# A change to a kernel

A Trainium2 kernel in Tile for eight cores. Each change is traced through the code before it is run; then its result is given, and at the end why.

## The inputs

From the reference program:

~~~python
D_MODEL = 2048
BATCH = 1
SEQ = 256
DEPTH = 1
MIX_WIDTH = D_MODEL
POOL_WIDTH = MIX_WIDTH // 2
POOL_WINDOWS = (2, 4, 8, 16)
POOL_GROUPS = len(POOL_WINDOWS)
POOL_GROUP_DIM = POOL_WIDTH // POOL_GROUPS
NSA_HEADS = 16
NSA_HEAD_DIM = (MIX_WIDTH - POOL_WIDTH) // NSA_HEADS
NSA_KV_GROUPS = 4
NSA_Q_PER_KV = NSA_HEADS // NSA_KV_GROUPS
KV_WIDTH = NSA_KV_GROUPS * NSA_HEAD_DIM
N_BRANCH = 3
CMP_BLOCK = 32
CMP_STRIDE = 16
CMP_HIDDEN = 256
SEL_BLOCK = 64
N_SEL = 8
WINDOW = 512
Q_BLOCK = 128
FORCE_SCORE = 1e4
IN_SPLITS = (POOL_WIDTH, NSA_HEADS * NSA_HEAD_DIM) + (KV_WIDTH,) * 6 + (NSA_HEADS * N_BRANCH,)
IN_WIDTH = sum(IN_SPLITS)
REL_BUCKETS = 32
REL_MAX_DIST = 128
PEER_HEADS = 8
PEER_N_KEYS = 128
PEER_N_EXPERTS = PEER_N_KEYS * PEER_N_KEYS
PEER_QUERY_DIM = 256
PEER_TOPK = 16
PEER_CHUNK = 128
PLE_DIM = 256
RMS_EPS = 1e-6
NEG_INF = -1e30
kernel_name = 'hybrid_pool_nsa_peer_block'
~~~

The reference program's inputs, by name, type and shape, before any split over the cores:

~~~text
x: bfloat16 [1, 256, 2048]
p: bfloat16 [1, 1, 256, 256]
rel_bias: bfloat16 [32, 16]
mix_norm_w: bfloat16 [1, 2048]
w_in: bfloat16 [1, 2048, 3632]
q_norm_w: bfloat16 [1, 64]
k_norm_w: bfloat16 [1, 64]
cmp_k_pos: bfloat16 [1, 32, 64]
cmp_k_w1: bfloat16 [1, 2048, 256]
cmp_k_b1: bfloat16 [1, 256]
cmp_k_w2: bfloat16 [1, 256, 64]
cmp_v_pos: bfloat16 [1, 32, 64]
cmp_v_w1: bfloat16 [1, 2048, 256]
cmp_v_b1: bfloat16 [1, 256]
cmp_v_w2: bfloat16 [1, 256, 64]
pool_w: bfloat16 [1, 4, 256, 256]
pool_scale: bfloat16 [1, 1024]
w_out: bfloat16 [1, 2048, 2048]
ffn_norm_w: bfloat16 [1, 2048]
peer_w_q: bfloat16 [1, 2048, 2048]
peer_sub_keys: bfloat16 [1, 8, 2, 128, 128]
peer_u: bfloat16 [1, 16384, 2048]
peer_v: bfloat16 [1, 16384, 2048]
ple_norm_w: bfloat16 [1, 2048]
ple_w_gate: bfloat16 [1, 2048, 2048]
ple_w_proj: bfloat16 [1, 256, 2048]
~~~

## The kernel

This version passes the check below.

~~~python
import math
import numpy as np
import concourse.bass as bass
import concourse.tile as tile
from concourse import mybir
BF = mybir.dt.bfloat16
F16 = mybir.dt.float16
F32 = mybir.dt.float32
U32 = mybir.dt.uint32
U16 = mybir.dt.uint16
ALU = mybir.AluOpType
ACTF = mybir.ActivationFunctionType
AX = mybir.AxisListType
G8 = [list(range(8))]
C8 = ("core_a", "core_b", "hbm")
EPS = 1e-6
FS = 1.0 / 16
PS = 1.0 / 64
def input_shard_spec():
    return {
        "rel_bias": (None, C8),
        "pool_w": (None, ("core_a", "core_b"), None, "hbm"),
        "pool_scale": (None, C8),
        "w_out": (None, None, C8),
        "cmp_k_pos": (None, "hbm", None),
        "cmp_v_pos": (None, "hbm", None),
        "cmp_k_w1": (None, "hbm", None),
        "cmp_v_w1": (None, "hbm", None),
        "peer_w_q": (None, None, C8),
        "peer_sub_keys": (None, C8, None, None, None),
        "peer_u": (None, C8, None),
        "peer_v": (None, C8, None),
        "ple_w_gate": (None, None, C8),
        "ple_w_proj": (None, None, C8),
    }
def _consts():
    idn = np.eye(128, dtype=np.float32)
    flip = idn[::-1].copy()
    sel = np.zeros((128, 2, 64), np.float32)
    for a in range(2):
        for n in range(64):
            sel[2 * n + a, a, n] = 1.0
    m = np.arange(512)
    rel = 256 - m
    r = np.maximum(rel, 0)
    logr = np.log(np.maximum(r, 1).astype(np.float32) / 16).astype(np.float32)
    large = 16 + (logr / np.float32(math.log(8.0)) * 16).astype(np.int32)
    bk = np.where(r < 16, r, np.minimum(large, 31))
    oh = np.zeros((33, 512), np.float32)
    for j in range(512):
        oh[bk[j] if rel[j] >= 0 else 32, j] = 1.0
    band = np.zeros((4, 256, 256), np.float32)
    for g, w in enumerate((2, 4, 8, 16)):
        for t in range(256):
            lo = max(t + 1 - w, 0)
            band[g, lo : t + 1, t] = 1.0 / (t + 1 - lo)
            band[g, t, t] -= 1.0
    return idn, flip, sel, oh, band
def kernel(tc, ins, outs):
    body(tc, ins, outs)
def body(tc, ins, outs, tap=None):
    nc = tc.nc
    if tap is None:
        tap = lambda name, ap: None
    out = outs[0][0]
    class Seq:
        def __init__(self, eng):
            self._eng = eng
        def __getattr__(self, name):
            f = getattr(self._eng, name)
            def call(*a, **k):
                r = f(*a, **k)
                tc.keep_in_program_order(r)
                return r
            return call
    V, S, T, P, Q = Seq(nc.vector), Seq(nc.scalar), Seq(nc.tensor), Seq(nc.gpsimd), Seq(nc.sync)
    idn, flip, sel, oh, band = _consts()
    import ml_dtypes
    bf = ml_dtypes.bfloat16
    iota = np.broadcast_to(np.arange(128, dtype=np.float32), (128, 128))
    u16 = lambda a, dt: np.ascontiguousarray(a.astype(dt)).view(np.uint16)
    c_all = nc.inline_tensor(
        np.concatenate(
            [
                u16(idn, bf),
                u16(flip, bf),
                u16(idn, np.float16),
                u16(np.ones((128, 128)), np.float16),
                u16(iota, np.float16),
                u16(sel.reshape(128, 128), np.float16),
            ],
            1,
        ),
        name="c_all",
    )
    c_id = nc.inline_tensor(idn.astype(bf), name="c_id")
    c_oh = nc.inline_tensor(oh.astype(bf), name="c_oh")
    c_band = nc.inline_tensor(band.astype(np.float16), name="c_band")
    pid_s = nc.sync.partition_id()
    pid_v = nc.vector.partition_id()
    pid_a = nc.scalar.partition_id()
    grp_s = pid_s // 2
    grp_v = pid_v // 2
    grp_a = pid_a // 2
    half_v = pid_v % 2
    dq = Q
    def after(inst, other):
        tc.add_manual_dep(
            inst.ins,
            other.ins.name,
            mybir.DependencyInfo(mybir.DependencyClass.Sync, mybir.DependencyReason.DATA),
            reason="turns on the DMA engines",
        )
        return inst
    ctx = []
    def enter(cm):
        v = cm.__enter__()
        ctx.append(cm)
        return v
    k0 = enter(tc.sbuf_pool(name="k0", bufs=1))
    rg = enter(tc.sbuf_pool(name="rg", bufs=1))
    ps = enter(tc.psum_pool(name="ps", bufs=1))
    SL = 4096
    def acc(shape, dt=F32, name="acc"):
        return ps.tile(shape, dt, name=name, tag="acc", bufs=2)
    def pst(shape, dt=F32, name="put"):
        return ps.tile(shape, dt, name=name, tag="ut", bufs=2)
    def ptr(shape, dt, name="ptr"):
        return ps.tile(shape, dt, name=name, tag="tr", bufs=2)
    def psm(shape, dt=F32, name="psm"):
        return ps.tile(shape, dt, name=name, tag="sm", bufs=2)
    def kt(shape, dt, name, **kw):
        return k0.tile(shape, dt, name=name, **kw)
    def rt(shape, dt, name, off):
        return rg.tile(shape, dt, name=name, offset=off * SL)
    class Coll:
        def __init__(self, shared, n):
            self.cm = tc.collective(replica_groups=G8, shared_outs=shared, sems=n)
            self.cc = self.cm.__enter__()
            self.k = 0
        def send(self, dst, src, **kw):
            sem = self.cc.sems[self.k]
            self.k += 1
            inc = self.cc.remote_dma_broadcast_einops(dst, src, remote_sem=sem, **kw)
            self.cc.wait_inc(sem, inc, acquire=[dst])
        def gather2(self, dsts, srcs, whole):
            sem = self.cc.sems[self.k]
            self.k += 1
            incs = []
            def part(z):
                incs.append(
                    self.cc.remote_dma_broadcast_einops(
                        dsts[z], srcs[z], remote_sem=sem, repeat="R p f -> S p R f"
                    )
                )
                if len(incs) == len(dsts):
                    self.cc.wait_inc(sem, sum(incs), acquire=[whole])
            return part
        def gather(self, dst, src):
            self.send(dst, src, repeat="R p f -> S p R f")
        def alltoall(self, dst, src):
            self.send(dst, src, rearrange="R p S f -> S p R f")
        def close(self):
            self.cm.__exit__(None, None, None)
    x_nat = rt([128, 2, 2048], BF, "x_nat", 4)
    call = kt([128, 768], U16, "call")
    mixw_n = kt([16, 128], BF, "mixw_n")
    NP = 326
    w_in = rt([128, 16, NP], BF, "w_in", 8)
    w_us = rt([128, 16, 256], BF, "w_us", 2)
    w_in_d = ins["w_in"][0].rearrange("(k p) c -> p k c", p=128)
    rb = kt([33, 2], BF, "rb")
    c_ohs = kt([33, 512], BF, "c_ohs")
    aq = S
    wz = kt([128, 128], BF, "wz")
    identb = kt([128, 128], BF, "identb")
    V.memset(wz[:], 0.0)
    V.memset(rb[32:33, :], -1e30)
    tiny = kt([128, 1], F32, "tiny")
    tiny2 = kt([128, 1], F32, "tiny2")
    V.memset(tiny[:], 0.0)
    dq.dma_start(out=mixw_n[:], in_=ins["mix_norm_w"][0].rearrange("(k p) -> k p", p=128))
    dq.dma_start(out=identb[:], in_=c_id[:, :])
    for i in range(2):
        dq.dma_start(out=x_nat[:, i, :], in_=ins["x"][0, 128 * i : 128 * i + 128, :])
    S.activation(tiny2[:], tiny[:], ACTF.Square)
    for q in range(4):
        dq.dma_start(
            out=w_in[:, 4 * q : 4 * q + 4, :],
            in_=w_in_d[:, 4 * q : 4 * q + 4, bass.ds(pid_s * NP + 1024, NP)],
        )
    def load_us(q):
        return dq.dma_start(
            out=w_us[:, 8 * q : 8 * q + 8, :], in_=w_in_d[:, 8 * q : 8 * q + 8, bass.ds(grp_s * 256, 256)]
        )
    load_us(0)
    P.dma_start(out=rb[0:32, :], in_=ins["rel_bias"][:, :])
    P.dma_start(out=c_ohs[:], in_=c_oh[:, :])
    P.dma_start(out=call[:], in_=c_all[:, :])
    qkw = kt([64, 2], BF, "qkw")
    P.dma_start(out=qkw[:, 0:1], in_=ins["q_norm_w"][0].rearrange("(p o) -> p o", o=1))
    P.dma_start(out=qkw[:, 1:2], in_=ins["k_norm_w"][0].rearrange("(p o) -> p o", o=1))
    identb = identb[:]
    flipb = call[:, 128:256].bitcast(BF)
    ident, ones16, iota16 = (call[:, 128 * z : 128 * z + 128].bitcast(F16) for z in (2, 3, 4))
    selm = call[:, 640:768].bitcast(F16).rearrange("p (a n) -> p a n", a=2)
    pos_n = []
    for z, kv in enumerate(("k", "v")):
        pn = kt([16, 64], BF, "pos" + kv)
        P.dma_start(out=pn[:], in_=ins["cmp_%s_pos" % kv][0])
        pos_n.append(pn)
    b1t = []
    for z, kv in enumerate(("k", "v")):
        bt = kt([128, 2], BF, "b1" + kv)
        P.dma_start(out=bt[:], in_=ins["cmp_%s_b1" % kv][0].rearrange("(m p) -> p m", p=128))
        b1t.append(bt)
    w1 = []
    for z, kv in enumerate(("k", "v")):
        w1.append(rt([128, 8, 256], BF, "w1" + kv, 12 + z))
    def load_w1(z):
        return dq.dma_start(
            out=w1[z][:], in_=ins["cmp_%s_w1" % "kv"[z]][0].rearrange("(m p) c -> p m c", p=128)
        )
    xc = kt([128, 2, 256], BF, "xc")
    fw_b = kt([128, 2], BF, "fw_b")
    pw_b = kt([128, 2], BF, "pw_b")
    sk_nat = kt([128, 2, 128], BF, "sk_nat")
    u_d, v_d = ins["peer_u"][0], ins["peer_v"][0]
    un, uT, vt, vq = {}, {}, {}, {}
    def load_u(j):
        un[j] = kt([128, 2048], BF, "un%d" % j, tag="un", bufs=3)
        return dq.dma_start(out=un[j][:], in_=u_d[j * 128 : (j + 1) * 128, :])
    def load_v(j):
        vt[j] = rt([128, 2048], BF, "vt%d" % j, 16 + j if j < 6 else j - 6)
        vq[j] = dq.dma_start(out=vt[j][:], in_=v_d[j * 128 : (j + 1) * 128, :])
        if j >= 2:
            after(vq[j], vq[j - 2])
    PR = [rt([128, 8, NP], F16, "PR%d" % i, 16 + 2 * i) for i in range(2)]
    poR = kt([128, 8, 256], F16, "poR")
    atR = [kt([128, 8, 128], F16, "atR%d" % i) for i in range(2)]
    x1R = [kt([128, 8, 256], F16, "x1R%d" % i) for i in range(2)]
    ssR = [kt([128, 8, 1], F32, "ssR%d" % i) for i in range(2)]
    rm = [kt([128, 8, 48], F16, "rm%d" % i) for i in range(2)]
    Wr = [kt([128, 8, 256], F16, "Wr%d" % i) for i in range(2)]
    hR = rt([128, 8, 60], F16, "hR", 14)
    c1 = Coll([t[:] for t in PR + [hR, poR] + atR + x1R + ssR + rm + Wr], 16)
    mhalf = kt([128, 16], F32, "mhalf")
    V.memset(mhalf[:], -0.5)
    onesf = kt([128, 1], F32, "onesf")
    V.memset(onesf[:], 1.0)
    def rsqrt_mean(dst, ssq, n, scale, shape, name):
        t = kt(shape, F32, name + "_t")
        c2 = 1.0 / (scale * scale)
        V.tensor_scalar(out=t[:], in0=ssq, scalar1=c2 / n, scalar2=EPS * c2, op0=ALU.mult, op1=ALU.add)
        P.tensor_tensor(out=dst, in0=t[:], in1=mhalf[0 : shape[0], 0 : int(np.prod(shape[1:]))], op=ALU.pow)
    ssq0 = kt([128, 2], F32, "ssq0")
    junk = rt([128, 2048], BF, "junk", 0)
    rstd0 = kt([128, 2], F32, "rstd0")
    xT = rt([128, 16, 256], F16, "xT", 6)
    wp0 = acc([128, 512], F32, "warm")
    def warm(n):
        for z in range(n):
            T.matmul(wp0[:, 0:128], wz[:], wz[:], start=True, stop=True)
    warm(22)
    mwp = psm([128, 16], BF, name="mwp")
    T.transpose(mwp[:], mixw_n[:], identb[0:16, 0:16])
    warm(8)
    mixwf = kt([128, 16], F32, "mixwf")
    V.tensor_copy(mixwf[:], mwp[:])
    pr_own = kt([128, 2, NP], F16, "pr_own")
    pts = [pst([128, 4, 256], BF, "xTp0"), pst([128, 4, 256], BF, "xTp1")]
    pts += [ptr([128, 4, 256], BF, "xTp2"), ptr([128, 4, 256], BF, "xTp3")]
    for i in range(2):
        for k in range(16):
            T.transpose(
                pts[k // 4][:, k % 4, i * 128 : (i + 1) * 128], x_nat[:, i, k * 128 : (k + 1) * 128], identb
            )
        if i == 0:
            warm(10)
        S.activation(junk[:], x_nat[:, i, :], ACTF.Square, accum_out=ssq0[:, i : i + 1])
    for k in range(16):
        if k % 4 != 3:
            V.tensor_scalar_mul(xT[:, k, :], pts[k // 4][:, k % 4, :], mixwf[:, k : k + 1])
        else:
            S.activation(xT[:, k, :], pts[k // 4][:, k % 4, :], ACTF.Copy, scale=mixwf[:, k : k + 1])
    HW = NP // 2
    pps = [[acc([128, HW], name="prp") for i in range(2)], [psm([128, HW], name="prq") for i in range(2)]]
    def in_proj(c, lo, hi):
        for k in range(lo, hi):
            for i in range(2):
                T.matmul(
                    pps[c][i][:],
                    xT[:, k, i * 128 : (i + 1) * 128],
                    w_in[:, k, c * HW : (c + 1) * HW],
                    start=(k == 0),
                    stop=(k == 15),
                )
    for k in range(8):
        in_proj(0, k, k + 1)
        in_proj(1, k, k + 1)
    in_proj(0, 8, 12)
    rsqrt_mean(rstd0[:], ssq0[:], 2048, 1.0, [128, 2], "rstd0")
    in_proj(0, 12, 16)
    rtp = ptr([2, 512], F32, "rtp")
    T.matmul(rtp[:], rb[:], c_ohs[:], start=True, stop=True)
    in_proj(1, 8, 16)
    halves = [slice(c * HW, (c + 1) * HW) for c in range(2)]
    send = [
        c1.gather2([PR[i][:, :, cs] for cs in halves], [pr_own[:, i, cs] for cs in halves], PR[i][:]) for i in range(2)
    ]
    for c in range(2):
        own0 = V.tensor_scalar_mul(pr_own[:, 0, halves[c]], pps[c][0][:], rstd0[:, 0:1])
        own1 = S.activation(pr_own[:, 1, halves[c]], pps[c][1][:], ACTF.Copy, scale=rstd0[:, 1:2])
        for i in range(2):
            send[i](c)
        if c == 0:
            rts = kt([2, 512], BF, "rts")
            S.copy(rts[:], rtp[:])
            BR = kt([128, 2, 384], BF, "BR")
            for h in range(2):
                row = rts[h : h + 1, 1:2]
                aq.dma_start(
                    out=BR[:, h, :], in_=bass.AP(tensor=rts.tensor, offset=row.offset, ap=[row.ap[0], [1, 128], [1, 384]])
                )
    us = kt([128, 2, 256], F16, "us")
    ups = [pst([128, 256], name="ups") for i in range(2)]
    def in_us(lo, hi):
        for k in range(lo, hi):
            for i in range(2):
                T.matmul(
                    ups[i][:], xT[:, k, i * 128 : (i + 1) * 128], w_us[:, k, :], start=(k == 0), stop=(k == 15)
                )
    in_us(0, 8)
    S.activation(tiny2[:], tiny[:], ACTF.Gelu)
    qkwf = kt([64, 2], F32, "qkwf")
    V.tensor_scalar_mul(qkwf[:, 0:1], qkw[:, 0:1], 0.125)
    V.tensor_copy(qkwf[:, 1:2], qkw[:, 1:2])
    posT = []
    for kv in range(2):
        pp = psm([128, 8], name="posp")
        for a in range(2):
            T.matmul(pp[64 * a : 64 * a + 64, :], pos_n[kv][:], selm[0:16, a, 0:8], start=True, stop=True)
        pt = kt([128, 8], F32, "posT%d" % kv)
        V.tensor_copy(pt[:], pp[:])
        posT.append(pt)
    after(after(load_w1(0), own1), own0)
    load_w1(1)
    load_us(1)
    bandt = kt([128, 2, 256], F16, "bandt")
    dq.dma_start(out=bandt[:], in_=c_band[bass.ds(grp_s, 1), :, :].rearrange("o (k p) t -> p (o k) t", p=128))
    w2 = []
    for z, kv in enumerate(("k", "v")):
        w2t = kt([128, 2, 64], BF, "w2" + kv)
        P.dma_start(out=w2t[:], in_=ins["cmp_%s_w2" % kv][0].rearrange("(m p) c -> p m c", p=128))
        w2.append(w2t)
    poolw = kt([128, 2, 128], BF, "poolw")
    P.dma_start(out=poolw[:], in_=ins["pool_w"][0, 0].rearrange("(k p) c -> p k c", p=128))
    pscale_b = kt([128, 1], BF, "pscale_b")
    P.dma_start(out=pscale_b[:], in_=ins["pool_scale"][0].rearrange("(p o) -> p o", o=1))
    w_out_d = ins["w_out"][0].rearrange("(k p) c -> p k c", p=128)
    w_out = rt([128, 16, 256], BF, "w_out", 20)
    def load_rest(first):
        after(dq.dma_start(out=w_out[:, 0:8, :], in_=w_out_d[:, 0:8, :]), first)
        dq.dma_start(out=w_out[:, 8:16, :], in_=w_out_d[:, 8:16, :])
        dq.dma_start(out=xc[:], in_=ins["x"][0, :, bass.ds(pid_s * 256, 256)].rearrange("(i p) c -> p i c", p=128))
        dq.dma_start(out=fw_b[:], in_=ins["ffn_norm_w"][0, bass.ds(pid_s * 256, 256)].rearrange("(k p) -> p k", p=128))
        dq.dma_start(out=pw_b[:], in_=ins["ple_norm_w"][0, bass.ds(pid_s * 256, 256)].rearrange("(k p) -> p k", p=128))
        dq.dma_start(out=sk_nat[:], in_=ins["peer_sub_keys"][0, 0].rearrange("s k d -> k s d"))
    w_q = kt([128, 16, 256], BF, "w_q", tag="wsq", bufs=1)
    units = []
    for j in range(16):
        units += [(j, 0), (j, 1)]
    def fill_pe():
        j, hf = units.pop(0)
        if j not in un:
            load_u(j)
        if hf == 0:
            uT[j] = rt([128, 16, 128], BF, "uT%d" % j, j)
        up = pst([128, 8, 128], BF, "up")
        for k in range(8):
            T.transpose(up[:, k, :], un[j][:, (hf * 8 + k) * 128 : (hf * 8 + k + 1) * 128], identb)
        if hf == 1 and 2 <= j < 13 and j + 3 not in un:
            load_u(j + 3)
        def out(e):
            if e == "v":
                V.tensor_copy(uT[j][:, 8 * hf : 8 * hf + 8, :], up[:])
            else:
                S.copy(uT[j][:, 8 * hf : 8 * hf + 8, :], up[:])
        return out
    def fill(engines):
        for e in engines:
            if units:
                fill_pe()(e)
    qk = kt([128, 2, 4, 64], F16, "qk")
    kvs = kt([128, 2, 6, 64], F16, "kvs")
    gts = kt([128, 2, 6], F32, "gts")
    qkn = kt([128, 2, 4, 64], F16, "qkn")
    qkT = kt([64, 4, 256], F16, "qkT", tag="ti", bufs=1)
    gsg = kt([128, 2, 6], F32, "gsg")
    prf = [PR[i][:].rearrange("p r f -> p (r f)") for i in range(2)]
    def slices(i):
        V.tensor_copy(
            kvs[:, i], prf[i][:, 1024:2560].rearrange("p (j c) -> p j c", j=6)[:, :, bass.ds(grp_v * 64, 64)]
        )
        V.tensor_copy(qk[:, i, 0:2], prf[i][:, bass.ds(pid_v * 128, 128)].rearrange("p (h d) -> p h d", h=2))
        S.activation(gts[:, i], prf[i][:, bass.ds(pid_a * 6 + 2560, 6)], ACTF.Tanh, scale=0.5)
    rr = [kt([128, 4], F32, "rr%d" % i) for i in range(2)]
    def squares(i):
        sq = kt([128, 4, 64], F32, "sq", tag="td", bufs=2)
        V.tensor_copy(qk[:, i, 2:4], kvs[:, i, 2:6:2])
        if i == 0:
            V.tensor_mul(sq[:], qk[:, i], qk[:, i])
        else:
            S.activation(sq[:], qk[:, i], ACTF.Square)
        return sq
    def norms(i, sq):
        ss = kt([128, 4], F32, "ss", bufs=2)
        V.reduce_sum(ss[:], sq[:], axis=AX.X)
        rsqrt_mean(rr[i][:], ss[:], 64, 1.0, [128, 4], "qkr%d" % i)
    def qk_n(i):
        V.tensor_tensor(
            out=qkn[:, i], in0=qk[:, i], in1=rr[i][:].unsqueeze(2).to_broadcast([128, 4, 64]), op=ALU.mult
        )
    def qk_t(i, on_act):
        tp = ptr([64, 4, 128], F16, "qkTp")
        for j in range(4):
            T.transpose(tp[:, j, :], qkn[:, i, j, :], ident)
        if on_act:
            S.activation(qkT[:, 0:2, i * 128 : (i + 1) * 128], tp[:, 0:2, :], ACTF.Copy, scale=qkwf[:, 0:1])
        else:
            V.tensor_scalar_mul(qkT[:, 0:2, i * 128 : (i + 1) * 128], tp[:, 0:2, :], qkwf[:, 0:1])
        if on_act:
            S.activation(qkT[:, 2:4, i * 128 : (i + 1) * 128], tp[:, 2:4, :], ACTF.Copy, scale=qkwf[:, 1:2])
        else:
            V.tensor_scalar_mul(qkT[:, 2:4, i * 128 : (i + 1) * 128], tp[:, 2:4, :], qkwf[:, 1:2])
        V.tensor_scalar(out=gsg[:, i], in0=gts[:, i], scalar1=0.5, scalar2=0.5, op0=ALU.mult, op1=ALU.add)
    kcT = kt([64, 16], F16, "kcT")
    vcm = kt([16, 64], F16, "vcm")
    Fs = []
    def cmp_fold(kv):
        ep = ptr([128, 128], F32, "ep")
        for i in range(2):
            for a in range(2):
                T.matmul(
                    ep[64 * a : 64 * a + 64, 64 * i : 64 * i + 64], kvs[:, i, kv, :], selm[:, a, :], start=True, stop=True
                )
        F = kt([128, 8, 16], F16, "F%d" % kv)
        V.tensor_tensor(
            out=F[:, :, 0:15],
            in0=ep[:, bass.ds(half_v * 8, 120)].rearrange("p (j m) -> p m j", m=8),
            in1=posT[kv][:].unsqueeze(2).to_broadcast([128, 8, 15]),
            op=ALU.add,
        )
        Fs.append(F)
    hp = ptr([128, 2, 2, 16], F32, "hp")
    h_own = kt([128, 60], F16, "h_own")
    h_sum = kt([128, 60], F32, "h_sum")
    hT = kt([128, 2, 2, 15], F16, "hTc")
    def cmp_hidden(kv):
        for hh in range(2):
            for m in range(8):
                T.matmul(
                    hp[:, kv, hh, 0:15],
                    w1[kv][:, m, hh * 128 : (hh + 1) * 128],
                    Fs[kv][:, m, 0:15],
                    start=(m == 0),
                    stop=(m == 7),
                )
    def cmp_send():
        r = V.tensor_tensor(
            out=h_own[:].rearrange("p (z j) -> p z j", z=4),
            in0=hp[:].rearrange("p k h j -> p (k h) j")[:, :, 0:15],
            in1=b1h[:].unsqueeze(2).to_broadcast([128, 4, 15]),
            op=ALU.add,
        )
        c1.gather(hR[:], h_own[:])
        load_rest(r)
        load_u(0)
        load_u(1)
    def cmp_gelu():
        hRf = hR[:].rearrange("p r f -> p (r f)")
        V.tensor_tensor(
            out=h_sum[:], in0=hRf[:, bass.ds(grp_v * 120, 60)], in1=hRf[:, bass.ds(grp_v * 120 + 60, 60)], op=ALU.add
        )
        S.activation(hT[:].rearrange("p k h j -> p (k h j)"), h_sum[:], ACTF.Gelu)
    def cmp_out(kv):
        cp = ptr([15, 64], F32, "cp")
        for hh in range(2):
            T.matmul(cp[:], hT[:, kv, hh, :], w2[kv][:, hh, :], start=(hh == 0), stop=(hh == 1))
        if kv == 1:
            V.tensor_copy(vcm[0:15, :], cp[:])
            return
        sqc = kt([15, 64], F32, "sqc")
        ssc = kt([15, 1], F32, "ssc")
        S.activation(sqc[:], cp[:], ACTF.Square, accum_out=ssc[:])
        rc = kt([15, 1], F32, "rc")
        rsqrt_mean(rc[:], ssc[:], 64, 1.0, [15, 1], "rc")
        return cp, rc
    def cmp_norm(kcs, rc, mid):
        kcn = kt([15, 64], F16, "kcn")
        V.tensor_scalar_mul(kcn[:], kcs[:], rc[:])
        ktp = ptr([64, 16], F16, "ktp")
        T.transpose(ktp[:, 0:15], kcn[:], ident[0:15, 0:15])
        mid()
        V.tensor_scalar_mul(kcT[:, 0:15], ktp[:, 0:15], qkwf[:, 1:2])
    def keep(n, bank):
        wp = bank([128, 4, 128], F32, "wpk")
        for z in range(n):
            T.matmul(wp[:], wz[:], wz[:].unsqueeze(1).to_broadcast([128, 4, 128]), start=True, stop=True)
    poT = kt([128, 256], F16, "poT")
    mxd = kt([128, 2, 256], F16, "mxd", tag="th_", bufs=1)
    def pool_mix(ch):
        mp = pst([128, 256], F32, "mp")
        T.matmul(mp[:], us[:, 0, ch * 128 : (ch + 1) * 128], bandt[:, 0, :], start=True, stop=False)
        T.matmul(mp[:], us[:, 1, ch * 128 : (ch + 1) * 128], bandt[:, 1, :], start=False, stop=True)
        V.tensor_copy(mxd[:, ch, :], mp[:])
    def pool_out():
        yp = pst([128, 256], F32, "yp")
        for ch in range(2):
            T.matmul(yp[:], poolw[:, ch, :], mxd[:, ch, :], start=(ch == 0), stop=(ch == 1))
        po = S.activation(poT[:], yp[:], ACTF.Copy, scale=pscale[:])
        c1.gather(poR[:], poT[:])
        after(dq.dma_start(out=w_q[:], in_=ins["peer_w_q"][0].rearrange("(k p) c -> p k c", p=128)), po)
    atT = kt([128, 2, 128], F16, "atT")
    mx = kt([128, 2, 2, 3], F32, "mx")
    nmx = kt([128, 2, 2, 3], F32, "nmx")
    sme = kt([128, 2, 2, 3], F32, "sme")
    fc = kt([128, 2, 2, 3], F32, "fc")
    pe = [kt([128, 2, 2, 128 * (i + 1)], F16, "pe%d" % i) for i in range(2)]
    pc = kt([128, 4, 16], F16, "pc")
    lps = {}
    def biases():
        lp0 = psm([128, 2, 2, 128], F32, "lp0")
        lp1 = [acc([128, 2, 256], F32, "lp1") for h in range(2)]
        lps.update({(0, 0): lp0[:, 0], (0, 1): lp0[:, 1], (1, 0): lp1[0][:], (1, 1): lp1[1][:], 0: lp0})
        b = BR[:].tensor
        p = BR[:].ap[0]
        o = BR[:].offset
        T.matmul(
            lp0[:], flipb, bass.AP(tensor=b, offset=o + 128, ap=[p, [384, 2], [0, 2], [1, 128]]), start=True, stop=False
        )
        for h in range(2):
            T.matmul(
                lp1[h][:], flipb, bass.AP(tensor=b, offset=o + 384 * h, ap=[p, [0, 2], [1, 256]]), start=True, stop=False
            )
        lc = lps["c"] = psm([128, 2, 2, 16], F32, "lc")
        T.matmul(
            lc[:, :, :, 0:15],
            flipb,
            bass.AP(tensor=b, offset=o + 159, ap=[p, [-128, 2], [384, 2], [16, 15]]),
            start=True,
            stop=False,
        )
    def lmm(i):
        nk = 128 * (i + 1)
        for h in range(2):
            for br in range(2):
                T.matmul(
                    lps[i, h][:, br, :],
                    qkT[:, h, i * 128 : (i + 1) * 128],
                    qkT[:, 2 + br, 0:nk],
                    start=False,
                    stop=br == 1 and (i == 1 or h == 1),
                )
    def lmax(i, heads=(0, 1)):
        if i == 0:
            V.reduce_max(mx[:, 0, :, 1:3], lps[0][:], axis=AX.X)
            nm(i, slice(0, 2))
        else:
            for h in heads:
                V.reduce_max(mx[:, 1, h, 1:3], lps[1, h], axis=AX.X)
                nm(i, slice(h, h + 1))
    def nm(i, h):
        V.tensor_scalar(
            out=nmx[:, i, h, 1:3], in0=mx[:, i, h, 1:3], scalar1=-1e29, scalar2=-1.0, op0=ALU.max, op1=ALU.mult
        )
    def exps(i, heads=(0, 1)):
        for h in heads:
            for br in range(2):
                S.activation(
                    pe[i][:, h, br, :],
                    lps[i, h][:, br, :],
                    ACTF.Exp,
                    bias=nmx[:, i, h, 1 + br : 2 + br],
                    accum_out=sme[:, i, h, 1 + br : 2 + br],
                )
    def cmp_scores():
        lc = lps["c"]
        for i in range(2):
            for h in range(2):
                T.matmul(
                    lc[:, i, h, 0:15],
                    qkT[:, h, i * 128 : (i + 1) * 128],
                    kcT[:, 0:15],
                    start=False,
                    stop=i == 1 and h == 1,
                )
        mxv = mx[:].rearrange("p i h b -> p (i h) b")
        V.reduce_max(mxv[:, :, 0:1], lc[:, :, :, 0:15].rearrange("p i h c -> p (i h) c"), axis=AX.X)
        nmxv = nmx[:].rearrange("p i h b -> p (i h) b")
        V.tensor_scalar(
            out=nmxv[:, :, 0:1], in0=mxv[:, :, 0:1], scalar1=-1e29, scalar2=-1.0, op0=ALU.max, op1=ALU.mult
        )
    def cmp_exps(i):
        lc = lps["c"]
        for h in range(2):
            S.activation(
                pc[:, 2 * i + h, 0:15],
                lc[:, i, h, 0:15],
                ACTF.Exp,
                bias=nmx[:, i, h, 0:1],
                accum_out=sme[:, i, h, 0:1],
            )
    def factors(i, lo, hi):
        f = fc[:, i, :, lo:hi]
        V.tensor_scalar_max(f, sme[:, i, :, lo:hi], 1e-30)
        V.reciprocal(f, f)
        V.tensor_mul(f, f, gsg[:, i].rearrange("p (h b) -> p h b", h=2)[:, :, lo:hi])
    ats = []
    at_p, at_T = {}, {}
    def at_weights(i):
        factors(i, 0, 3)
        for h in range(2):
            V.tensor_scalar_mul(pc[:, 2 * i + h, 0:15], pc[:, 2 * i + h, 0:15], fc[:, i, h, 0:1])
        for h in range(2):
            for br in range(2):
                V.tensor_scalar_mul(pe[i][:, h, br, :], pe[i][:, h, br, :], fc[:, i, h, 1 + br : 2 + br])
    def at_turn(i):
        nt = i + 1
        pts = [ptr([128, 2 * nt + (2 if h == 0 else 0), 128], F16, "pt%d" % h) for h in range(2)]
        ct = pts[0][:, 2 * nt :, :]
        for h in range(2):
            T.transpose(ct[0:15, h, :], pc[:, 2 * i + h, 0:15], ident)
        for h in range(2):
            for br in range(2):
                for kk in range(nt):
                    T.transpose(pts[h][:, br * nt + kk, :], pe[i][:, h, br, kk * 128 : (kk + 1) * 128], ident)
        at_p[i] = pts
    def at_copy(i, engines):
        nt = i + 1
        pts = at_p[i]
        pcT = kt([16, 2, 128], F16, "pcT", bufs=2)
        pT = [kt([128, 4, 128], F16, "pT", tag="tg", bufs=2) for h in range(2)]
        jobs = [(pcT[0:15], pts[0][0:15, 2 * nt :, :]), (pT[0][:, 0 : 2 * nt, :], pts[0][:, 0 : 2 * nt, :])]
        jobs.append((pT[1][:, 0 : 2 * nt, :], pts[1][:]))
        for e, (o, a) in zip(engines, jobs):
            (V.tensor_copy if e == "v" else S.copy)(o, a)
        at_T[i] = pcT, pT
    def at_out(i):
        nt = i + 1
        pcT, pT = at_T[i]
        ot = acc([128, 128], F32, "ot")
        for h in range(2):
            o_ = ot[64 * h : 64 * h + 64, :]
            T.matmul(o_, vcm[0:15, :], pcT[0:15, h, :], start=True, stop=False)
            for br in range(2):
                for kk in range(nt):
                    T.matmul(
                        o_,
                        kvs[:, kk, 3 + 2 * br, :],
                        pT[h][:, br * nt + kk, :],
                        start=False,
                        stop=br == 1 and kk == nt - 1,
                    )
        ats.append(S.copy(atT[:, i, :], ot[:]))
        c1.gather(atR[i][:], atT[:, i, :])
    fw = kt([128, 2], F32, "fw")
    xcT = kt([128, 2, 256], F32, "xcT", tag="ta", bufs=1)
    xcw = kt([128, 2, 256], F32, "xcw", tag="tb", bufs=1)
    skT = kt([128, 2, 128], BF, "skT")
    def prep_xc():
        V.tensor_scalar_mul(fw[:], fw_b[:], FS)
        xcp = psm([128, 2, 256], BF, "xcp")
        for ct in range(2):
            for i in range(2):
                T.transpose(xcp[:, ct, i * 128 : (i + 1) * 128], xc[:, i, ct * 128 : (ct + 1) * 128], identb)
        skp = psm([128, 2, 128], BF, "skp")
        for s in range(2):
            T.transpose(skp[:, s, :], sk_nat[:, s, :], identb)
        return xcp, skp
    def prep_xcw(xcp):
        for ct in range(2):
            S.activation(xcw[:, ct, :], xcp[:, ct, :], ACTF.Copy, scale=fw[:, ct : ct + 1])
    def prep_xcT(xcp, skp):
        S.copy(xcT[:], xcp[:])
        S.copy(skT[:], skp[:])
    xps = {}
    def x1_pool(i, bank):
        xps[i] = [bank([128, 128], F32, "x1p%d" % ct) for ct in range(2)]
        for ct in range(2):
            for r in range(8):
                T.matmul(
                    xps[i][ct][:],
                    w_out[:, r, ct * 128 : (ct + 1) * 128],
                    poR[:, r, i * 128 : (i + 1) * 128],
                    start=(r == 0),
                    stop=False,
                )
    keep(2, acc)
    slices(0)
    sq0 = squares(0)
    slices(1)
    norms(0, sq0)
    sq1 = squares(1)
    b1h = kt([128, 4], F32, "b1h")
    cmp_fold(0)
    cmp_fold(1)
    keep(1, acc)
    norms(1, sq1)
    qk_n(0)
    biases()
    keep(4, ptr)
    qk_t(0, True)
    for kv in range(2):
        S.mul(b1h[:, 2 * kv : 2 * kv + 2], b1t[kv][:], 0.5)
    qk_n(1)
    cmp_hidden(0)
    cmp_hidden(1)
    cmp_send()
    lmm(0)
    qk_t(1, False)
    in_us(8, 9)
    lmax(0)
    lmm(1)
    in_us(9, 12)
    cmp_gelu()
    lmax(1, (0,))
    kcs_rc = cmp_out(0)
    in_us(12, 16)
    keep(2, ptr)
    S.activation(tiny2[:], tiny[:], ACTF.Exp)
    lmax(1, (1,))
    exps(0)
    cmp_norm(*kcs_rc, lambda: keep(1, ptr))
    cmp_scores()
    V.tensor_scalar_mul(us[:, 0], ups[0][:], rstd0[:, 0:1])
    V.tensor_scalar_mul(us[:, 1], ups[1][:], rstd0[:, 1:2])
    cmp_exps(0)
    cmp_out(1)
    keep(3, ptr)
    exps(1)
    cmp_exps(1)
    at_weights(0)
    pool_mix(0)
    pool_mix(1)
    keep(1, ptr)
    at_turn(0)
    at_copy(0, "aaa")
    pscale = kt([128, 1], F32, "pscalef")
    S.copy(pscale[:], pscale_b[:])
    pool_out()
    at_weights(1)
    xs = prep_xc()
    at_out(0)
    after(load_u(2), ats[0])
    prep_xcw(xs[0])
    keep(1, acc)
    at_turn(1)
    x1_pool(0, pst)
    at_copy(1, "vva")
    at_out(1)
    prep_xcT(*xs)
    x1T = kt([128, 2, 256], F32, "x1T")
    m1 = kt([128, 2, 256], F16, "m1")
    m1i = []
    m1s = kt([128, 2], F32, "m1s")
    def x1_stage(i):
        xp = xps[i]
        tsl = slice(i * 128, (i + 1) * 128)
        for ct in range(2):
            for r in range(8):
                T.matmul(
                    xp[ct][:],
                    w_out[:, 8 + r, ct * 128 : (ct + 1) * 128],
                    atR[i][:, r, :],
                    start=False,
                    stop=(r == 7),
                )
            m = V.scalar_tensor_tensor(
                out=m1[:, i, ct * 128 : (ct + 1) * 128],
                in0=xp[ct][:],
                scalar=fw[:, ct : ct + 1],
                in1=xcw[:, ct, tsl],
                op0=ALU.mult,
                op1=ALU.add,
            )
        m1i.append(m)
        c1.gather(x1R[i][:], m1[:, i, :])
        sqx = kt([128, 2, 128], F32, "sqx", tag="td", bufs=2)
        for ct in range(2):
            V.tensor_add(x1T[:, ct, tsl], xp[ct][:], xcT[:, ct, tsl])
            S.activation(sqx[:, ct], x1T[:, ct, tsl], ACTF.Square)
        def ssq():
            sp = ptr([128, 1], F32, "ssp")
            for ct in range(2):
                T.matmul(sp[:], sqx[:, ct, :], onesf[:], start=(ct == 0), stop=(ct == 1))
            V.tensor_copy(m1s[:, i : i + 1], sp[:])
            c1.gather(ssR[i][:], m1s[:, i : i + 1])
        return ssq
    qpT = kt([128, 2, 2, 128], F16, "qpT")
    r1 = kt([128, 2], F32, "r1")
    R1 = kt([128, 2, 128], F32, "R1")
    ssb = kt([128, 2, 2, 128], F32, "ssb", tag="tcc", bufs=1)
    top = kt([128, 2, 2, 16], F32, "top")
    tix = kt([128, 2, 2, 16], U32, "tix")
    best = kt([128, 2, 16], F32, "best")
    bpos = kt([128, 2, 16], U32, "bpos")
    tixf = kt([128, 2, 2, 16], F32, "tixf")
    p12 = kt([128, 2, 2, 16], U32, "p12")
    p12f = kt([128, 2, 2, 16], F32, "p12f")
    m2 = kt([128, 2, 3, 16], F16, "m2")
    nb = kt([128, 2], F32, "nb")
    eb = kt([128, 2, 16], F32, "eb")
    se = kt([128, 2], F32, "se")
    def rstd1(i):
        st = kt([128, 1], F32, "st1", bufs=2)
        V.reduce_sum(st[:], ssR[i][:].rearrange("p r o -> p (r o)"), axis=AX.X)
        rsqrt_mean(r1[:, i : i + 1], st[:], 2048, 1.0 / FS, [128, 1], "r1_%d" % i)
        dg = kt([128, 128], F16, "dg", bufs=2)
        V.tensor_scalar_mul(dg[:], ident, r1[:, i : i + 1])
        def spread():
            rp = psm([128, 128], name="rp")
            T.matmul(rp[:], ones16, dg[:], start=True, stop=True)
            S.copy(R1[:, i, :], rp[:])
        return spread
    def x1k(i, k):
        return x1R[i][:, k // 2, (k % 2) * 128 : (k % 2) * 128 + 128]
    def query(i, mid=lambda: None):
        qp = ptr([128, 2, 128], F32, "qp")
        for s in range(2):
            for k in range(16):
                T.matmul(
                    qp[:, s, :], w_q[:, k, s * 128 : (s + 1) * 128], x1k(i, k), start=(k == 0), stop=(k == 15)
                )
        S.copy(qpT[:, i], qp[:])
        mid()
        sp = psm([128, 2, 128], name="scp")
        for s in range(2):
            T.matmul(sp[:, s, :], qpT[:, i, s, :], skT[:, s, :], start=True, stop=True)
        S.copy(ssb[:, i], sp[:])
    def topk(i):
        sc = [ssb[:, i, s, :] for s in range(2)]
        s2 = [kt([128, 128], F32, "s2", bufs=2) for s in range(2)]
        for s in range(2):
            V.max(out=top[:, i, s, 0:8], in_=sc[s])
        for s in range(2):
            V.max_index(out=tix[:, i, s, 0:8], in_max=top[:, i, s, 0:8], in_values=sc[s])
            V.match_replace(out=s2[s][:], in_to_replace=top[:, i, s, 0:8], in_values=sc[s], imm_value=-3e38)
        yield
        for s in range(2):
            V.max(out=top[:, i, s, 8:16], in_=s2[s][:])
        for s in range(2):
            V.max_index(out=tix[:, i, s, 8:16], in_max=top[:, i, s, 8:16], in_values=s2[s][:])
        yield
        V.tensor_copy(tixf[:, i], tix[:, i])
        cd = kt([128, 16, 16], F32, "cd", tag="tj", bufs=1)
        V.tensor_tensor(
            out=cd[:],
            in0=top[:, i, 0, :].unsqueeze(2).to_broadcast([128, 16, 16]),
            in1=top[:, i, 1, :].unsqueeze(1).to_broadcast([128, 16, 16]),
            op=ALU.add,
        )
        cdf = cd[:].rearrange("p a b -> p (a b)")
        V.max(out=best[:, i, 0:8], in_=cdf)
        V.max_index(out=bpos[:, i, 0:8], in_max=best[:, i, 0:8], in_values=cdf)
        cd2 = kt([128, 256], F32, "cd2", tag="tk", bufs=1)
        V.match_replace(out=cd2[:], in_to_replace=best[:, i, 0:8], in_values=cdf, imm_value=-3e38)
        V.max(out=best[:, i, 8:16], in_=cd2[:])
        V.max_index(out=bpos[:, i, 8:16], in_max=best[:, i, 8:16], in_values=cd2[:])
        V.tensor_single_scalar(out=p12[:, i, 0], in_=bpos[:, i], scalar=4, op=ALU.logical_shift_right)
        V.tensor_single_scalar(out=p12[:, i, 1], in_=bpos[:, i], scalar=15, op=ALU.bitwise_and)
        V.tensor_copy(p12f[:, i], p12[:, i])
        V.tensor_scalar(
            out=nb[:, i : i + 1], in0=best[:, i, 0:1], scalar1=r1[:, i : i + 1], scalar2=-1.0, op0=ALU.mult, op1=ALU.mult
        )
        yield
        eq = [kt([128, 16, 16], F32, "eq", tag="te", bufs=2) for s in range(2)]
        for s in range(2):
            V.tensor_tensor(
                out=eq[s][:],
                in0=p12f[:, i, s].unsqueeze(2).to_broadcast([128, 16, 16]),
                in1=iota16[:, 0:16].unsqueeze(1).to_broadcast([128, 16, 16]),
                op=ALU.is_equal,
            )
        for s in range(2):
            V.tensor_tensor(
                out=eq[s][:], in0=eq[s][:], in1=tixf[:, i, s].unsqueeze(1).to_broadcast([128, 16, 16]), op=ALU.mult
            )
        for s in range(2):
            with nc.allow_low_precision(reason="integers below 128"):
                V.reduce_sum(m2[:, i, 1 + s, :], eq[s][:], axis=AX.X)
        S.activation(
            eb[:, i], best[:, i], ACTF.Exp, bias=nb[:, i : i + 1], scale=r1[:, i : i + 1], accum_out=se[:, i : i + 1]
        )
        yield
        V.reciprocal(se[:, i : i + 1], se[:, i : i + 1])
        V.tensor_scalar_mul(m2[:, i, 0, :], eb[:, i], se[:, i : i + 1])
        c1.gather(rm[i][:], m2[:, i].rearrange("p f k -> p (f k)"))
    hG = kt([128, 16, 256], F16, "hG")
    def routing(i):
        rc_ = kt([128, 3, 8, 16], F16, "rc_")
        V.tensor_copy(rc_[:], rm[i][:].rearrange("p r (f k) -> p f r k", f=3))
        enp = ptr([128, 3, 128], F16, "enp")
        for f in range(3):
            T.transpose(enp[:, f, :], rc_[:, f].rearrange("p r k -> p (r k)"), ident)
        EN = kt([128, 3, 16], F32, "EN", bufs=2)
        V.tensor_copy(EN[:], enp[:, :, bass.ds(pid_v * 16, 16)])
        Ws = kt([128, 8, 16, 16], F16, "Ws%d" % i, tag="sd", bufs=2)
        for q in range(4):
            Aq = kt([128, 4, 128], F16, "Aq", bufs=2)
            Bq = kt([128, 4, 128], F16, "Bq", tag="tg", bufs=2)
            for z in range(4):
                t = 4 * q + z
                V.tensor_scalar(
                    out=Aq[:, z], in0=iota16, scalar1=EN[:, 1, t : t + 1], scalar2=EN[:, 0, t : t + 1],
                    op0=ALU.is_equal, op1=ALU.mult,
                )
                (V if z == 3 else P).tensor_scalar(
                    out=Bq[:, z], in0=iota16, scalar1=EN[:, 2, t : t + 1], scalar2=None, op0=ALU.is_equal
                )
            yield
            wp = psm([128, 4, 128], name="wp")
            for z in range(4):
                T.matmul(wp[:, z, :], Bq[:, z, :], Aq[:, z, :], start=True, stop=True)
            S.copy(Ws[:].rearrange("p s j t -> p t (s j)")[:, 4 * q : 4 * q + 4, :], wp[:])
        c1.alltoall(Wr[i][:], Ws[:].rearrange("p s j t -> p s (j t)"))
    def weigh(i):
        wv = Wr[i][:].rearrange("p r (j t) -> p j r t", j=16)
        for q in range(4):
            hv = hG[:, 4 * q : 4 * q + 4, i * 128 : (i + 1) * 128].rearrange("p j (r t) -> p j r t", r=8)
            V.tensor_tensor(out=hv, in0=hv, in1=wv[:, 4 * q : 4 * q + 4], op=ALU.mult)
    hps = {}
    def fp(i, j, fills=("", "")):
        g, z = j // 4, j % 4
        while units and units[0][0] <= j:
            fill("a")
        if z == 0:
            hps[i, g] = acc([128, 4, 128], name="hp2")
        for k in range(16):
            T.matmul(hps[i, g][:, z, :], uT[j][:, k, :], x1k(i, k), start=(k == 0), stop=(k == 15))
            if k % 8 == 7:
                fill(fills[k // 8])
    def ev(i, g):
        hv = hG[:, 4 * g : 4 * g + 4, i * 128 : (i + 1) * 128]
        V.tensor_tensor(
            out=hv, in0=hps[i, g][:], in1=R1[:, i, :].unsqueeze(1).to_broadcast([128, 4, 128]), op=ALU.mult
        )
    def gel(i, g):
        hv = hG[:, 4 * g : 4 * g + 4, i * 128 : (i + 1) * 128]
        S.activation(hv, hv, ACTF.Gelu)
    def step(g, n=1):
        for _ in range(n):
            next(g, None)
    ssq0_ = x1_stage(0)
    after(load_u(3), m1i[0])
    x1_pool(1, psm)
    e2 = fill_pe()
    ssq0_()
    e2("a")
    e3 = fill_pe()
    ssq1_ = x1_stage(1)
    after(load_u(4), m1i[1])
    e3("a")
    e4 = fill_pe()
    query(0)
    e4("v")
    ssq1_()
    tk0, tk1 = topk(0), topk(1)
    fp(0, 0, "aa")
    rp0 = rstd1(0)
    step(tk0, 2)
    fp(0, 1, "aa")
    rp0()
    query(1, lambda: fp(0, 2, "aa"))
    step(tk0)
    step(tk0)
    rp1 = rstd1(1)
    fp(0, 3, "aa")
    rp1()
    ev(0, 0)
    step(tk0)
    fp(0, 4, "aa")
    step(tk1, 2)
    fp(0, 5, "aa")
    step(tk1)
    fp(0, 6, "aa")
    step(tk1)
    fp(0, 7, "aa")
    ev(0, 1)
    step(tk1)
    rt0 = routing(0)
    fp(0, 8, "aa")
    gel(0, 0)
    step(rt0)
    for j in range(9, 12):
        fp(0, j, "va")
        step(rt0)
    ev(0, 2)
    gel(0, 1)
    step(rt0)
    fp(0, 12, "va")
    gel(0, 2)
    rt1 = routing(1)
    fp(0, 13, "va")
    step(rt1)
    fp(0, 14)
    fp(0, 15)
    ev(0, 3)
    gel(0, 3)
    for j in range(6):
        load_v(j)
    for g in range(4):
        for j in range(4 * g, 4 * g + 4):
            fp(1, j)
            if j % 3 == 2:
                step(rt1)
            if j >= 8:
                load_v(j - 2)
        ev(1, g)
        gel(1, g)
        if g == 1:
            weigh(0)
        if g == 2:
            w_g = kt([128, 16, 256], BF, "w_g", tag="wsq", bufs=1)
            dq.dma_start(out=w_g[:], in_=ins["ple_w_gate"][0].rearrange("(k p) c -> p k c", p=128))
            p_nat = kt([128, 2, 256], BF, "p_nat")
            dq.dma_start(out=p_nat[:], in_=ins["p"][0, 0].rearrange("(i p) f -> p i f", p=128))
            w_proj = kt([128, 2, 256], BF, "w_proj")
            dq.dma_start(out=w_proj[:], in_=ins["ple_w_proj"][0].rearrange("(k p) c -> p k c", p=128))
    load_v(14)
    load_v(15)
    rs0 = kt([128, 8, 256], F16, "rs0", tag="sd", bufs=2)
    vps = [acc([128, 512], name="vp0"), acc([128, 512], name="vp1"), pst([128, 512], name="vp2"), pst([128, 512], name="vp3")]
    def sp0(lo, hi):
        for j in range(lo, hi):
            for d in range(4):
                T.matmul(
                    vps[d][:], hG[:, j, 0:128], vt[j][:, d * 512 : (d + 1) * 512], start=(j == 0), stop=(j == 15)
                )
    sp0(0, 8)
    weigh(1)
    pw = kt([128, 2], F32, "pw")
    V.tensor_scalar_mul(pw[:], pw_b[:], PS)
    identf = kt([128, 128], F32, "identf")
    V.tensor_copy(identf[:], ident)
    sp0(8, 10)
    ppp = ptr([128, 2, 256], BF, "ppp")
    for fk in range(2):
        for i in range(2):
            T.transpose(ppp[:, fk, i * 128 : (i + 1) * 128], p_nat[:, i, fk * 128 : (fk + 1) * 128], identb)
    pTs = kt([128, 2, 256], BF, "pTs")
    S.copy(pTs[:], ppp[:])
    sp0(10, 11)
    pph = kt([128, 2, 256], F32, "pph", tag="ti", bufs=1)
    for i in range(2):
        pp2 = psm([128, 256], name="pp2")
        for fk in range(2):
            T.matmul(pp2[:], pTs[:, fk, i * 128 : (i + 1) * 128], w_proj[:, fk, :], start=(fk == 0), stop=(fk == 1))
        S.mul(pph[:, i, :], pp2[:], 0.5)
    sp0(11, 12)
    x1n = kt([128, 2, 256], F32, "x1n", tag="tcc", bufs=1)
    for i in range(2):
        np_ = psm([128, 256], name="x1np")
        for ct in range(2):
            T.transpose(np_[:, ct * 128 : (ct + 1) * 128], x1T[:, ct, i * 128 : (i + 1) * 128], identf[:])
        S.copy(x1n[:, i, :], np_[:])
    c1.close()
    rr0 = rt([128, 8, 256], F16, "rr0", 10)
    rr1 = rt([128, 4, 8, 64], F16, "rr1", 11)
    x2R = [rt([128, 2, 8, 128], F16, "x2R%d" % i, 12 + i) for i in range(2)]
    fR = [rt([128, 8, 256], BF, "fR%d" % i, 14 + i) for i in range(2)]
    s2R = [kt([128, 8, 1 + i], F32, "s2R%d" % i) for i in range(2)]
    c2 = Coll([t[:] for t in [rr0, rr1] + x2R + fR + s2R], 15)
    x2n = kt([128, 2, 256], F32, "x2n", tag="ta", bufs=1)
    m3 = kt([128, 2, 2, 128], F16, "m3", tag="th_", bufs=1)
    m3s = kt([128, 3], F32, "m3s")
    x1pw = kt([128, 128], F32, "x1pw", tag="tb", bufs=1)
    S.activation(x1pw[64:128], x1T[64:128, 1, 128:256], ACTF.Copy, scale=pw[64:128, 1:2])
    def x2_turn(i, c0, n):
        ct, z = c0 // 128, c0 % 128
        pp = ptr([128, 128], F32, "ppT")
        T.transpose(pp[z : z + n, :], x2n[:, i, c0 : c0 + n], identf[:])
        S.activation(m3[z : z + n, i, ct, :], pp[z : z + n, :], ACTF.Copy, scale=pw[z : z + n, ct : ct + 1])
        c2.gather(x2R[i][z : z + n, ct], m3[z : z + n, i, ct, :])
    def ssq_part(i, lo, hi, col):
        sq2 = kt([128, 256], F32, "sq2", tag="tk", bufs=1)
        S.activation(sq2[:, lo:hi], x2n[:, i, lo:hi], ACTF.Square, accum_out=m3s[:, col : col + 1])
    gps = {}
    def gate(i, ct):
        if ct == 0:
            gps[i] = psm([128, 256], name="gp")
        for r in range(8):
            T.matmul(
                gps[i][:], x2R[i][:, ct, r, :], w_g[:, 2 * r + ct, :], start=(ct == 0 and r == 0), stop=(ct == 1 and r == 7)
            )
    def finish(i):
        st = kt([128, 1], F32, "st2", bufs=2)
        V.reduce_sum(st[:], s2R[i][:].rearrange("p r o -> p (r o)"), axis=AX.X)
        r2 = kt([128, 1], F32, "r2", bufs=2)
        rsqrt_mean(r2[:], st[:], 2048, 0.5 / PS, [128, 1], "r2_%d" % i)
        th = kt([128, 256], F32, "th", tag="te", bufs=2)
        S.activation(th[:], gps[i][:], ACTF.Tanh, scale=r2[:])
        V.scalar_tensor_tensor(out=th[:], in0=th[:], scalar=1.0, in1=pph[:, i, :], op0=ALU.add, op1=ALU.mult)
        fin = kt([128, 256], BF, "fin", bufs=2)
        V.tensor_add(fin[:], th[:], x2n[:, i, :])
        for z in range(0, 128, 128 // (1 + i)):
            zz = slice(z, z + 128 // (1 + i))
            c2.gather(fR[i][zz], fin[zz])
        for z in range(0, 128, 128 // (1 + i)):
            zz = slice(z, z + 128 // (1 + i))
            (S if z else Q).dma_start(
                out=out[i * 128 + zz.start : i * 128 + zz.stop, :], in_=fR[i][zz].rearrange("p r c -> p (r c)")
            )
    sp0(12, 16)
    for d in range(4):
        o_ = rs0[:, 2 * d : 2 * d + 2, :].rearrange("p s c -> p (s c)")
        if d % 2 == 0:
            V.tensor_copy(o_, vps[d][:])
        else:
            S.copy(o_, vps[d][:])
    c2.alltoall(rr0[:], rs0[:])
    def sum0():
        V.reduce_sum(x2n[:, 0, :], rr0[:].rearrange("p r c -> p c r"), axis=AX.X)
        V.tensor_add(x2n[:, 0, :], x2n[:, 0, :], x1n[:, 0, :])
    rs1 = kt([128, 4, 8, 64], F16, "rs1", tag="sd", bufs=2)
    def sp1(q, mid=lambda: None):
        for hf in range(2):
            vp = acc([128, 4, 64], name="vq")
            for j in range(16):
                T.matmul(
                    vp[:],
                    hG[:, j, 128:256],
                    vt[j][:].rearrange("p (s c) -> p s c", s=8)[:, 4 * hf : 4 * hf + 4, 64 * q : 64 * q + 64],
                    start=(j == 0),
                    stop=(j == 15),
                )
            if hf == 0:
                S.copy(rs1[:, q, 0:4], vp[:])
                mid()
            elif q < 3:
                S.copy(rs1[:, q, 4:8], vp[:])
            else:
                V.tensor_copy(rs1[:, q, 4:8], vp[:])
        c2.alltoall(rr1[:, q], rs1[:, q])
    def sum1(q):
        c = slice(64 * q, 64 * q + 64)
        V.reduce_sum(x2n[:, 1, c], rr1[:, q].rearrange("p r c -> p c r"), axis=AX.X)
        V.tensor_add(x2n[:, 1, c], x2n[:, 1, c], x1n[:, 1, c])
    def sum1_last():
        sum1(3)
        pp = ptr([128, 128], F32, "ppT1")
        for r in range(8):
            T.matmul(pp[64:128, :], rr1[:, 3, r, :], ident, start=(r == 0), stop=(r == 7))
        V.scalar_tensor_tensor(
            out=m3[64:128, 1, 1, :], in0=pp[64:128, :], scalar=pw[64:128, 1:2], in1=x1pw[64:128], op0=ALU.mult, op1=ALU.add
        )
        c2.gather(x2R[1][64:128, 1], m3[64:128, 1, 1, :])
        ssq_part(1, 192, 256, 2)
        c2.gather(s2R[1][:], m3s[:, 1:3])
    def turn0():
        x2_turn(0, 0, 128)
        x2_turn(0, 128, 128)
    def keep_warm(n):
        wp = pst([128, 512], name="wp1")
        for z in range(n):
            T.matmul(wp[:], wz[:], vt[z % 8][:, 0:512], start=True, stop=True)
    def mid2():
        sum1(1)
        gate(0, 0)
        gate(0, 1)
        x2_turn(1, 0, 128)
        finish(0)
    sum0()
    sp1(0)
    ssq_part(0, 0, 256, 0)
    c2.gather(s2R[0][:], m3s[:, 0:1])
    sp1(1, turn0)
    sum1(0)
    sp1(2, mid2)
    sp1(3)
    sum1(2)
    gate(1, 0)
    x2_turn(1, 128, 64)
    ssq_part(1, 0, 192, 1)
    sum1_last()
    keep_warm(4)
    gate(1, 1)
    finish(1)
    tap("x2n", x2n[:])
    c2.close()
    for cm in reversed(ctx):
        cm.__exit__(None, None, None)
~~~

## The check

Each version is built for the chip and then run in the instruction-level simulator with its race detector on. The run must end, and the outputs must be finite and agree with the reference within bounds. A version can fail by a data race, a semaphore race, a deadlock, NaN or inf, wrong values, a read of memory that it has not written, or a refusal by the build. The simulator fills memory that was never written with NaN and refuses most reads of bytes that still belong to an earlier tile. Tile gives a tile its slot at its first write; tiles of one tag take their slots in the order in which the code first writes them, while other ready work may be reordered; a deadlock over slots is found when the kernel is built.

## Change 1, to the kernel above

~~~diff
--- before.py
+++ after.py
@@ -370,13 +370,13 @@
     units = []
     for j in range(16):
         units += [(j, 0), (j, 1)]
-    def fill_pe():
+    def fill_pe(bank=pst):
         j, hf = units.pop(0)
         if j not in un:
             load_u(j)
         if hf == 0:
             uT[j] = rt([128, 16, 128], BF, "uT%d" % j, j)
-        up = pst([128, 8, 128], BF, "up")
+        up = bank([128, 8, 128], BF, "up")
         for k in range(8):
             T.transpose(up[:, k, :], un[j][:, (hf * 8 + k) * 128 : (hf * 8 + k + 1) * 128], identb)
         if hf == 1 and 2 <= j < 13 and j + 3 not in un:
@@ -754,11 +754,16 @@
     at_out(0)
     after(load_u(2), ats[0])
     prep_xcw(xs[0])
-    keep(1, acc)
+    e0 = fill_pe(acc)
     at_turn(1)
+    at_copy(1, "vva")
+    e0("v")
+    e0 = fill_pe(acc)
+    e1 = fill_pe(ptr)
+    e0("v")
+    at_out(1)
     x1_pool(0, pst)
-    at_copy(1, "vva")
-    at_out(1)
+    e1("v")
     prep_xcT(*xs)
     x1T = kt([128, 2, 256], F32, "x1T")
     m1 = kt([128, 2, 256], F16, "m1")
@@ -956,14 +961,11 @@
     x1_pool(1, psm)
     e2 = fill_pe()
     ssq0_()
-    e2("a")
-    e3 = fill_pe()
+    e2("v")
+    load_u(4)
+    query(0, lambda: fill("v"))
     ssq1_ = x1_stage(1)
-    after(load_u(4), m1i[1])
-    e3("a")
-    e4 = fill_pe()
-    query(0)
-    e4("v")
+    fill("a")
     ssq1_()
     tk0, tk1 = topk(0), topk(1)
     fp(0, 0, "aa")
~~~

### Trace

1. The diff, hunk by hunk.
 - Hunk 1: `fill_pe` takes `bank=pst`, and `up` ([128,8,128] BF, 2048 bytes per partition, one PSUM bank) comes from that allocator.
 - Hunk 2: `keep(1, acc)` goes. Units (0,0) and (0,1) are transposed into tag "acc" and unit (1,0) into tag "tr". `at_copy(1, "vva")` and `at_out(1)` move ahead of `x1_pool(0, pst)`. Three V copies write `uT[0]` and `uT[1]`.
 - Hunk 3: `e2` becomes unit (1,1), copied by V. `load_u(4)` loses its `after`. `query(0, lambda: fill("v"))` moves ahead of `x1_stage(1)`, with unit (2,0) inside it. After `x1_stage(1)` comes `fill("a")`, unit (2,1). Tags touched: "ut", "tr", "sm", "un".

2. Hunk 1, legality. `acc`, `ptr` and `pst` all take (shape, dt, name), so `bank([128, 8, 128], BF, "up")` fits each of them. The operands are BF with a BF output, and transposes write the input dtype. 8*128*2 = 2048 bytes is exactly one bank, as the Trainium skill's PSUM page gives it. The four tags at `bufs=2` make 8 banks, which is all there is. Closed.

3. Hunk 2, tag "acc", two slots. First writes run: `lp1[0]`, `lp1[1]`, `ot` of `at_out(0)`, up(0,0), up(0,1), `ot` of `at_out(1)`, then `hps`. Could one wait for a later reader?
 - `ot`(0) takes `lp1[0]`'s slot, whose last reader is `exps(1)`, earlier.
 - up(0,0) takes `lp1[1]`'s slot, also last read by `exps(1)`.
 - up(0,1) takes `ot`(0)'s slot, freed by `S.copy(atT[:, i, :], ot[:])`.
 - `ot`(1) takes up(0,0)'s slot, freed by the first `e0("v")`, which is before it in code.
 - `hps[0,0]` takes up(0,1)'s slot, freed by the second `e0("v")`.
 All readers precede. The rebinding of `e0` is harmless, since each closure holds its own `j`, `hf` and `up`, and the first is called before the name is reused.

4. Hunk 2, tag "tr". `at_turn(1)` takes both slots, with `pts[0]` of 6*128*2 = 1536 bytes and `pts[1]` of 1024. up(1,0) then needs the slot of `pts[0]`. Its readers are the first two jobs of `at_copy(1, "vva")`, both on V and both now ahead of `e1 = fill_pe(ptr)`. up(1,0) is freed by `e1("v")`, ahead of the next "tr" tiles (`ssp`, `qp`). Closed.

5. Hunk 2, data. `un[0]` and `un[1]` are loaded inside `cmp_send`, before any of these fills. `uT[0]` lies at offset 0, where `junk` was last written by the opening squares. `uT[1]` lies at slot 1, which no earlier tile covers. `kvs`, `vcm` and `pT` for `at_out(1)` are all written earlier. `x1_pool(0, pst)` moves later, but its reader `x1_stage(0)` still follows it. Closed.

6. Hunk 3, tag "un", `bufs=3`: un0, un1 and un2 fill the slots. `load_u(3)` needs un0, whose transposes (0,0) and (0,1) are now already traced. `load_u(4)` needs un1, whose last transpose is unit (1,1) in `e2 = fill_pe()`, just ahead. The dropped `after` only set timing, since the slot release still orders the load. Unit (2,0) finds `2 in un` from `load_u(2)`. Unit (2,1) then issues `load_u(5)` into un2's slot after its own transposes. Closed.

7. Hunk 3, tag "ut". `x1_pool(0, pst)` holds both slots until `x1_stage(0)`'s V operations read them. up(1,1), up(2,0) and up(2,1) come after those reads, each with its copy close behind. `uT[2]` at slot 2 replaces `w_us`, last read by `in_us(12, 16)`. Closed.

8. Hunk 3, tag "sm": `psm` fixes `tag="sm", bufs=2`. `prep_xc` takes both slots for `xcp` and `skp`. Both are last read in `prep_xcT`, so they are free by the time of `x1_pool(1, psm)`.
 - That call does `xps[i] = [bank([128, 128], F32, "x1p%d" % ct) for ct in range(2)]` and starts a matmul group in each, with `start=(r == 0), stop=False`. Both "sm" slots are now held by `xps[1][0]` and `xps[1][1]`.
 - Their remaining accessors are in `x1_stage(1)`: eight matmuls per `ct` with `stop=(r == 7)`, then `V.scalar_tensor_tensor(... in0=xp[ct][:] ...)` and `V.tensor_add(x1T[:, ct, tsl], xp[ct][:], ...)`.

9. Does anything between `x1_pool(1, psm)` and `x1_stage(1)` ask for a third "sm" tile? The new order is `e2 = fill_pe()` (tag "ut"), `ssq0_()` (tag "tr"), `e2("v")`, `load_u(4)`, `query(0, ...)`.
 - Inside `query`, `qp` is "tr". After `mid()` comes `sp = psm([128, 2, 128], name="scp")`, which is tag "sm".
 - Its first write is `T.matmul(sp[:, s, :], qpT[:, i, s, :], skT[:, s, :], ...)`. Both slots are held, so this matmul must wait for the release of `xps[1][0]`.
 - Before the change, `query(0)` stood after `x1_stage(1)`, so the reads that free `xps[1]` preceded `scp`. The move reverses that.

10. Could the scheduler rescue it by running `x1_stage(1)`'s matmuls first? `T` is `Seq(nc.tensor)`, and each call does `tc.keep_in_program_order(r)`. The `scp` matmuls therefore stand ahead of `x1_stage(1)`'s matmuls on the tensor queue.
 - The chain is: `scp` matmul waits for release of `xps[1][0]`; the release waits for V's reads in `x1_stage(1)`; those reads wait for its `T.matmul` with `stop=(r == 7)`; that matmul waits behind `scp` in program order. This is a closed cycle.
 - V has the same order: `fill("v")` precedes and does not release "sm".
 - A different name gives no other slot, because the tag is explicit. The tiles cannot share a bank either, since PSUM tiles are padded to one bank and there are two slots.

11. Remaining place: `fill("a")` after `x1_stage(1)` uses "ut" and raises nothing. `ssq1_` uses "tr", free after `qpT` is copied. No other fault is found there.

12. Weighing. The "acc", "tr", "ut" and "un" reorderings all have their readers ahead of the reuse. The "sm" tag does not: three tiles must be live in two slots, and the only instructions that could free one are queued behind the third on the tensor engine. This does not depend on timing and is met when slots are assigned, before any value is computed. The forecast is a slot deadlock found when the kernel is built.

Verdict before the run: it deadlocks (chance of passing: 3 in 100).

### Result

The version deadlocked.

~~~text
concourse.bass_interp.DeadlockException: Deadlock detected!
Tile un5_966 (needed by I-967, InstDMACopy from kernel.py::72) is waiting for a slot of tag 'un' of pool 'k0' (bufs=3); all of that tag's slots are held by un2_713, un3_845, un4_881.
Tile scp_928 (needed by I-929, InstMatmult from kernel.py::72) is waiting for a slot of tag 'sm' of pool 'ps' (bufs=2); all of that tag's slots are held by x1p0_847, x1p1_848.
If the tiles on a line above must be live at the same time, raise bufs= for their tag or give some of them another tag.
Core 0, ins I-930, InstMatmult from kernel.py::72 deadlocked waiting for instruction I-929, InstMatmult from kernel.py::72 to start in instruction I-930
Core 0, ins I-931, InstTensorCopy from kernel.py::72 deadlocked waiting for instruction I-930, InstMatmult from kernel.py::72 to complete in instruction I-931
Core 0, ins I-938, InstMatmult from kernel.py::72 deadlocked waiting for instruction I-937, InstMatmult from kernels/tile_own_0bd52590
~~~

## Trying a fix

Steps 8 to 10 found it: `scp_928` lacks an "sm" slot while `x1p0_847` and `x1p1_848` hold both. `un5_966` waits only because unit (2,1), which releases `un2_713`, stands behind it. Moving `scp` to "tr" keeps the new order and the early `x1_pool(1, psm)`.

~~~diff
--- before.py
+++ after.py
@@ -840,5 +840,5 @@
         S.copy(qpT[:, i], qp[:])
         mid()
-        sp = psm([128, 2, 128], name="scp")
+        sp = ptr([128, 2, 128], F32, "scp")
         for s in range(2):
             T.matmul(sp[:, s, :], qpT[:, i, s, :], skT[:, s, :], start=True, stop=True)
~~~

In `query(0)`, `scp` takes the "tr" slot of `ssp`, whose V copy is already traced; the next `ssp` takes that of `qp`, freed by `S.copy(qpT[:, i], qp[:])`. In `query(1)` every reader again precedes the reuse. At 1024 bytes `scp` fits one bank, and the tag count stays at 8 banks. `load_u(5)` then follows the last read of `un2`. The remaining risk is an ordering fault in the moved fills that the deadlock hid. Chance of passing: 91 in 100.

The patched version passed the check.

The pass confirms that one "sm" tile too many blocked the build and that `un5` fell with it. The patch cures the fault for the check (the patched version was not run on a chip). It keeps every line of the change and adds "tr" reuse waits: `scp` now waits for the copy out of `ssp`, and a later `ssp` for that out of `qp`. The code shows another place: `x1_pool(1, psm)` could stand after `query(0, ...)`, untested.

## Why change 1 failed

The rule is that a tile can wait for a slot only if the reads that free it do not stand behind that wait. Here `Seq` passes every tensor call to `tc.keep_in_program_order`, so the stage's matmuls cannot run ahead of `scp`. The kernel before change 1 had the same `psm` line, protected by running `x1_stage(1)` before `query(0)`.

On a chip. The build stops while the instructions are being ordered, so no program exists and nothing reaches a chip.

The trace in hindsight. Steps 8 to 10 decided it, and they hold. Step 11 is incomplete: it says that `fill("a")` raises nothing, though the `load_u(5)` that step 6 places there is the other blocked tile reported. That load is a victim, since the transposes of unit (2,1), the last to read `un2`, stand behind `scp` on the tensor queue. The patched version leaves the "un" lines alone and passes, which bears this out. It also runs `load_u(4)` without the `after` of step 6, and the check finds no fault in that.

To carry over. When a call is moved between opening a group of PSUM tiles and the stage that frees them, count every tile of that tag first written in the gap, including those inside the called helper. Subtract the group's open tiles from `bufs` first: where nothing is left, as here, a single such tile blocks if the stage that frees the group is held behind that tile's first write. Remember that an engine kept in program order cannot run the freeing matmuls early.
